# A change to a kernel

A Trainium2 kernel in raw Bass. Each change is traced through the code before it is run; then its result is given, and at the end why.

## The inputs

From the reference program:

~~~python
D_MODEL = 1024
BATCH = 1
SEQ = 512
DEPTH = 2
HEAD_DIM = 64
RET_HEADS = 4
RET_DK = 64
RET_DV = 128
DIL_HEADS = 4
SB_HEADS = 4
MIX_WIDTH = RET_HEADS * RET_DV + DIL_HEADS * HEAD_DIM + SB_HEADS * HEAD_DIM
IN_SIZES = (RET_HEADS * RET_DK, RET_HEADS * RET_DK, RET_HEADS * RET_DV, RET_HEADS * RET_DV,
            DIL_HEADS * HEAD_DIM, DIL_HEADS * HEAD_DIM, DIL_HEADS * HEAD_DIM,
            SB_HEADS * HEAD_DIM, SB_HEADS * HEAD_DIM, SB_HEADS * HEAD_DIM)
IN_WIDTH = sum(IN_SIZES)
D_FF = 2816
BLOCK = 128
RET_CHUNK = 128
WINDOWS = (128, 512, 2048)
DILATIONS = (1, 4, 16)
ROPE_THETA = 10000.0
ALPHA = (2.0 * DEPTH) ** 0.25
BETA = (8.0 * DEPTH) ** -0.25
LN_EPS = 1e-5
GN_EPS = 1e-6
FFN_RES = 0.5
N_MOD = 9
ROT_DIM = HEAD_DIM // 4
ROPE_THETA_2 = 500000.0
A_HEADS = (D_MODEL // 2) // (2 * HEAD_DIM)
B_HEADS = (D_MODEL // 2) // HEAD_DIM
KV_LORA = D_MODEL // 4
IDX_HEADS = 4
IDX_DIM = 64
TOPK_MAX = 256
QBLOCK = 128
C_WIDTH = D_MODEL // 2
CONV_W = 3
def setup_inputs(seed=0):
    out = dict(first_inputs(seed))
    for name, value in second_inputs(seed + 1).items():
        if name != "x":
            out[name + "_2"] = value
    return out
def setup_inputs(seed=0):
    import zlib
    import numpy as np
    out = dict(_drawn_inputs(seed))
    spreads = {}
    factors = {'g_xattn_2': 8.0,
     'g_mem_2': 5.845,
     'gq_x_2': 8.0,
     'gk_x_2': 8.0,
     'lam_q1_2': 6.734,
     'lam_q2_2': 6.533,
     'g_kv_b_2': 5.274,
     'gq_b_2': 8.0,
     'gk_b_2': 8.0,
     'g_kidx_2': 3.614,
     'pool_scale_2': 3.533}
    for name, (base, spread) in spreads.items():
        noise = np.random.default_rng([zlib.crc32(name.encode()), seed]).standard_normal(out[name].shape)
        drawn = base * np.exp(spread * noise) if base else spread * noise
        out[name] = __import__('jax').numpy.asarray(drawn.astype(out[name].dtype))
    for name, factor in factors.items():
        out[name] = (out[name] * factor).astype(out[name].dtype)
    return out
~~~

## The kernel

This version passes the check below. Parts that the changes do not touch are left out, as marked.

~~~python
from contextlib import ExitStack
import numpy as np
import concourse.bass as bass
from concourse import mybir
F32 = mybir.dt.float32
F32R = mybir.dt.float32r
I32 = mybir.dt.int32
ALU = mybir.AluOpType
ACT = mybir.ActivationFunctionType
AXX = mybir.AxisListType.X
P = 128
S = 512
D = 1024
NT = D // P
# ... lines 15 to 18 left out
TWO_PI = 6.283185307179586
C1 = 6.28125
C2 = float(np.float32(TWO_PI - C1))
C3 = float(np.float32(TWO_PI - C1 - C2))
PI_LOW = float(np.nextafter(np.float32(np.pi), np.float32(0)))
# ... lines 24 to 46 left out
class Queue:
# ... lines 48 to 50 left out
    def __call__(self, waits, fn, sig=True, sem=None):
# ... lines 52 to 56 left out
        if sig and sem is None:
# ... lines 58 to 70 left out
    def done(self, *tokens):
        self.w = list(tokens)
        self.busy = False
# ... lines 74 to 78 left out
    def get(self, first=None):
        for _ in self.slots:
            i = self.i % len(self.slots)
            s = self.slots[i]
            self.i += 1
            if not s.busy and i < (first or len(self.slots)):
                break
        assert not s.busy
        s.busy = True
        return s
class Prog:
    def __init__(self, nc, dram, out, plan, mem, tag):
        self.nc, self.dram, self.out, self.plan, self.tag = nc, dram, out, plan, tag
# ... lines 92 to 100 left out
        self.HH = mem["HH"]
        self.HL = mem["HL"]
# ... lines 103 to 107 left out
        self.C = mem["C"]
# ... lines 109 to 118 left out
        self.POSI = mem["POSI"]
        self.COS2 = mem["COS2"]
        self.SIN2 = mem["SIN2"]
        self.c1 = mem["c1"]
        self.c2 = mem["c2"]
        self.c2n = mem["c2n"]
# ... lines 125 to 127 left out
        self.one = mem["one"]
# ... lines 129 to 134 left out
        self.col1024 = mem["col1024"]
        self.col256 = mem["col256"]
        self.col128 = mem["col128"]
# ... lines 138 to 140 left out
        self.banks = Ring([b[:, :] for b in self.psum[0:6]])
        self.held = Ring([b[:, :] for b in self.psum[6:8]])
        self.tmp = Ring([self.TMP[:, i, :] for i in range(self.TMP.shape[1])])
# ... lines 144 to 155 left out
        self.base = []
        self.fill = []
        self.hfree = []
        self.ada_acc, self.ada_sum = None, None
        self.every, self.since = 0, 0
        self.bg, self.active, self.depth, self.spare = [], [], 5, 0
    def alloc(self, ctx, name, shape, dt=F32):
        self.nalloc += 1
        return ctx.enter_context(self.nc.sbuf_tensor(f"{name}_{self.tag}{self.nalloc}", shape, dt))
    def more_tmp(self, ctx, n):
        t = self.alloc(ctx, "xt", [P, n, S])
        new = [Slot(t[:, i, :]) for i in range(n)]
        for x in new:
            x.w = self.base
        self.tmp.slots.extend(new)
        return new
    def less_tmp(self, new):
        assert not any(x.busy for x in new)
        self.tmp.slots = [x for x in self.tmp.slots if x not in new]
    def barrier(self):
        self.base = [(q.key, q.n) for q in (self.pe, self.act, self.dve, self.pool) if q.n]
    def load(self, key, dst, src, waits=()):
        n = self.ndma.get(key, 0) + 1
        self.ndma[key] = n
        self.sp(list(waits), lambda e: e.dma_start(dst, src), sem=key)
        return (key, 16 * n)
# ... lines 182 to 184 left out
        name, idx, raw = self.plan[j]
        src = self.dram[name][idx]
# ... lines 187 to 191 left out
        name, idx, raw = self.plan[j]
# ... lines 193 to 195 left out
        src, wh, wl = self.STAGE[:, slot, 0:n], self.WH[:, ws, 0:n], self.WL[:, ws, 0:n]
# ... lines 197 to 206 left out
    def take(self, name, idx, raw=False):
        j = self.taken
        self.taken += 1
        self.order.append((name, idx, raw))
        if self.plan is None:
            a = self.WH[:, 0, :]
            if raw:
                return j, self.STAGE[:, 0, :], [], 0
            self.ada_step()
            return j, a, a, [], 0
        assert self.plan[j] == (name, idx, raw)
        if raw:
            return j, self.STAGE[:, j % self.NS, :], self.landed[j], 0
        done = 0
        for i in range(max(j, self.nsplit), len(self.plan)):
            if i > j:
                done += 1
            if done > self.NW - 1 or i >= j + self.NS:
                break
            if self.plan[i][2]:
                if i > j:
                    done -= 1
                continue
            if i > j and (i not in self.landed):
                break
            if i >= self.nsplit:
                self.split(i)
                self.nsplit = i + 1
        wh, wl, toks, ws = self.split_of[j]
        self.ada_step()
        return j, wh, wl, toks, ws
    def release(self, ch, token):
        if self.ada_sum:
            self.ada_sum()
            self.ada_sum = None
        if self.plan is not None:
            self.wslot[ch[-1]] = [token]
# ... lines 244 to 247 left out
    def mm(self, waits, out, lhsT, rhs, start=True, stop=True, sig=False):
        return self.pe(waits, lambda e: e.matmul(out, lhsT, rhs, start=start, stop=stop,
                                                 skip_group_check=True), sig=sig)
    def mm3(self, waits, out, ah, al, bh, bl, start, stop, sig=False):
        self.mm(waits, out, ah, bh, start, False)
        self.mm([], out, ah, bl, False, False)
        return self.mm([], out, al, bh, False, stop, sig)
    def feat(self, ch, kt, nc_, t, X, xt, N=S, M=P, off=None):
        _, wh, wl, toks, _ = ch
        whv = wh[:, 0:kt * nc_].rearrange("p (k n) -> p k n", k=kt)
        wlv = wl[:, 0:kt * nc_].rearrange("p (k n) -> p k n", k=kt)
        a = t * P if off is None else off
        b = self.banks.get()
        for k in range(kt):
            tok = self.mm3([toks, xt[k], b.w], b.ap[0:M, 0:N], whv[:, k, a:a + M], wlv[:, k, a:a + M],
                           X[0][:, k, 0:N], X[1][:, k, 0:N], k == 0, k == kt - 1, sig=(k == kt - 1))
            if k % 4 == 3:
                self.tick()
        return b, tok
    def feat2(self, ch, kt, X, xt, eager=False, N=S):
        if not eager:
            for t in range(2):
                yield self.feat(ch, kt, 256, t, X, xt, N)
            return
        _, wh, wl, toks, _ = ch
        whv = wh[:, 0:kt * 256].rearrange("p (k n) -> p k n", k=kt)
        wlv = wl[:, 0:kt * 256].rearrange("p (k n) -> p k n", k=kt)
        bs = [self.banks.get(), self.banks.get()]
        tok = [None, None]
        for k in range(kt):
            for t in range(2):
                tok[t] = self.mm3([toks, xt[k], bs[t].w], bs[t].ap[:, 0:N], whv[:, k, t * P:(t + 1) * P],
                                  wlv[:, k, t * P:(t + 1) * P], X[0][:, k, 0:N], X[1][:, k, 0:N],
                                  k == 0, k == kt - 1, sig=(k == kt - 1))
            if k % 2 == 1:
                self.tick()
        yield bs[0], tok[0]
        yield bs[1], tok[1]
    def toks(self, ch, kt, nc_, tiles, X, xt, cols=None, n=None, view=None):
        _, wh, wl, toks, _ = ch
# ... lines 288 to 300 left out
    def parts(self, hi, lo, src, waits, lo_on=None, free=()):
        th = self.act([waits, list(free)], lambda e: e.activation(hi, src, ACT.Copy))
        q = lo_on or self.pool
        tl = q([waits, th, list(free)], lambda e: e.tensor_tensor(lo, src, hi.bitcast(F32), ALU.subtract))
        return [th, tl]
    def stat(self, b, col, step, src, tok, rhs, start, stop, n=1, tiles=4):
        for i in range(tiles):
            t = self.mm([tok, b.w], b.ap[:, i * step + col:i * step + col + n], src[:, i * P:(i + 1) * P],
                        rhs, start if i == 0 else False, stop, sig=(i == tiles - 1))
        return t
    def rsqrt(self, src, n, eps, waits):
        y = self.yr.get()
        d, v, u, a, g, yy = self.dve, self.NV[:, 0:n], self.NU[:, 0:n], self.NA[:, 0:n], self.NG[:, 0:n], y.ap[:, 0:n]
        t = d([waits, (d.key, d.n)], lambda e: e.tensor_scalar(v, src, eps, None, ALU.add))
        read = t
        t = d([t], lambda e: e.tensor_scalar(u, v.bitcast(I32), 1, None, ALU.logical_shift_right))
        t = d([t, y.w], lambda e: e.tensor_scalar(yy.bitcast(I32), u, -1.0, float(0x5F3759DF), ALU.mult, ALU.add))
        for _ in range(3):
            t = d([t], lambda e: e.tensor_tensor(a, yy, yy, ALU.mult))
            t = d([t], lambda e: e.scalar_tensor_tensor(g, a, -0.5, v, ALU.mult, ALU.mult))
            t = d([t], lambda e: e.scalar_tensor_tensor(yy, g, 1.5, yy, ALU.add, ALU.mult))
        return y, t, read
    def spread(self, y, cols, tok, ring=None, tiles=4):
        b = (ring or self.banks).get()
        for i in range(tiles):
            c = cols[i]
            t = self.mm([tok, b.w], b.ap[:, i * P:(i + 1) * P], y[:, c:c + 1].to_broadcast([P, P]),
                        self.ident, sig=(i == tiles - 1))
        return b, t
# ... lines 330 to 333 left out
        ch = self.take("w_ada", l * 36 + c, raw=True)
# ... lines 335 to 338 left out
        ts, last = self.ada_rows(w, c, acc, ch[2])
# ... lines 340 to 344 left out
    def ada_rows(self, w, c, acc, loaded):
# ... lines 346 to 356 left out
        ts = self.dve(t, lambda e: e.tensor_tensor(a0, a0, a1, ALU.add))
# ... lines 358 to 372 left out
        dst, bias = self.MOD[:, at:at + 2 * n], self.vec("b_ada", at, 2 * n)
# ... lines 374 to 412 left out
    def vec(self, name, i=0, n=1):
        at = VEC[name][0] + i
        return self.VEC[:, at:at + n]
# ... lines 416 to 423 left out
        self.ht = self.to_h(lambda n: [t, tsh, self.x_t[n]], s.ap, sh)
# ... lines 425 to 429 left out
        ht, prev = [], None
# ... lines 431 to 446 left out
        g, tg = self.mod(l, which)
# ... lines 448 to 460 left out
    def layer_norm(self, l, idx, mean, nxt):
        gain, beta = self.vec("ln_gain", l * 24 + idx * 8, 8), self.vec("ln_bias", l * 24 + idx * 8, 8)
        s = self.small.get()
        A, B, AG, AB = (s.ap[:, 8 * i:8 * i + 8] for i in range(4))
# ... lines 465 to 474 left out
        acc, ta = mean.w
# ... lines 476 to 478 left out
        rd, sq = [], []
# ... lines 480 to 498 left out
        y, t, read = self.rsqrt(var.ap[:, 0:4], 4, 1e-5, [tv])
# ... lines 500 to 523 left out
        tv = None
# ... lines 525 to 532 left out
        sq[n][1] = eng([t, u], lambda e: e.tensor_tensor(q.ap, q.ap, r.ap, ALU.add))
        r.done(sq[n][1])
    def rms_norm(self, name, l, sums=None, meanwhile=None):
        if sums is None:
            sums = Slot(None)
            self.square_of(sums, range(NT))
        acc, ta = sums.w
        st = self.held.get()
        tv = self.stat(st, 0, 1, acc.ap, ta, self.col1024, True, True)
        acc.done(tv)
        y, t, read = self.rsqrt(st.ap[:, 0:4], 4, 1e-6, [tv])
        st.done(read)
        if meanwhile:
            meanwhile[0]()
        b, tb = self.spread(y.ap, range(4), t)
        y.done(tb)
        self.ht = []
        for n in range(NT):
            x, g, q = self.XR[:, n, :], self.vec(name, l * 8 + n), self.tmp.get()
            t = self.dve([tb, q.w, self.x_t[n], self.vec_t], lambda e: e.scalar_tensor_tensor(q.ap, x, g, b.ap, ALU.mult, ALU.mult))
            self.ht.append(self.parts(self.HH[:, n, :], self.HL[:, n, :], q.ap, [t],
                                      self.dve if n % 2 else self.pool, self.hfree))
            q.done(*self.ht[n])
        b.done(t)
        if meanwhile:
            meanwhile[1]()
    def ffn(self, kind, names, l, groups, update, mean):
        H = (self.HH, self.HL)
        self.barrier()
        base = self.base
        sums = Slot(None)
        with ExitStack() as ctx:
            A = [(self.alloc(ctx, "ah", [P, 8, S], F32R), self.alloc(ctx, "al", [P, 8, S], F32R)) for _ in range(2)]
# ... lines 566 to 618 left out
        self.barrier()
# ... lines 620 to 644 left out
    def project_out(self, name, idx0, kt, nc_, Y, yt, update, mean):
        sums, done = Slot(None), []
        per = nc_ // P
        for c in range(NT // per):
            ch = self.take(name, idx0 + c)
            for t in range(per):
                b, tok = self.feat(ch, kt, nc_, t, Y, yt)
                update(per * c + t, b, tok)
                done.append(per * c + t)
            self.release(ch, tok)
            if mean:
                last = c == NT // per - 1
                f = self.mean_of if mean == "ln" else self.square_of
                f(sums, done if last else done[:-2])
                done = done[-2:]
        self.hfree = [tok]
        return sums
    def copy_out(self, dst, b, tok, waits=(), scale=None, q=None, src=None):
        src = b.ap if src is None else src
        q = q or self.act
        if q is self.act:
            if scale is None:
                t = q([tok, list(waits)], lambda e: e.activation(dst, src, ACT.Copy))
            else:
                t = q([tok, list(waits)], lambda e: e.activation(dst, src, ACT.Copy, scale=scale))
        else:
            t = q([tok, list(waits)], lambda e: e.tensor_copy(dst, src))
        return t
    def rope(self, x, tok, perm, cos, sin, ctok=()):
# ... lines 674 to 693 left out
    def until(self, ready):
        while not ready():
            self.tick()
    def pipeline(self, units=()):
        self.bg.extend(units)
        while self.bg or self.active:
            self.tick()
    def softmax_rows(self, src, n, bias, tok, extra=(), mask_from=None):
        q, sm = self.tmp.get(), self.small.get()
        e_, mx, nm, sm_, rc = q.ap[:, 0:n], sm.ap[:, 0:1], sm.ap[:, 1:2], sm.ap[:, 2:3], sm.ap[:, 3:4]
        if bias is not None:
            t = self.dve([tok, q.w, sm.w, list(extra)], lambda e: e.tensor_tensor_reduce(
                e_, src.ap[:, 0:n], bias, 1.0, -3e38, ALU.add, ALU.max, mx))
            src.done(t)
            t = self.dve([t], lambda e: e.tensor_scalar(nm, mx, -1.0, None, ALU.mult))
            t = self.act([t], lambda e: e.activation(e_, e_, ACT.Exp, bias=nm, accum_out=sm_))
        else:
            t = self.dve([tok, sm.w], lambda e: e.tensor_reduce(mx, src.ap[:, 0:n], AXX, ALU.max))
            t = self.dve([t], lambda e: e.tensor_scalar(nm, mx, -1.0, None, ALU.mult))
            t = self.act([t, q.w], lambda e: e.activation(e_, src.ap[:, 0:n], ACT.Exp, bias=nm, accum_out=sm_))
# ... lines 714 to 719 stand in the diff
        yield
        e_, rc = q.ap[:, 0:n], sm.ap[:, 3:4]
        t = self.dve([t], lambda e: e.reciprocal(rc, sm.ap[:, 2:3]))
        t = self.dve([t], lambda e: e.tensor_scalar(e_, e_, rc, None, ALU.mult))
        sm.done(t)
        yield
        b = self.banks.get()
        for j in range(n // P):
            tt = self.pe([t, b.w], lambda e, j=j: e.transpose(b.ap[:, j * P:(j + 1) * P], e_[:, j * P:(j + 1) * P], self.ident),
                         sig=(j == n // P - 1))
        q.done(tt)
        p = self.tmp.get()
        t = self.act([tt, p.w], lambda e: e.activation(p.ap[:, 0:n], b.ap[:, 0:n], ACT.Copy))
        b.done(t)
        yield
        o = out()
        for j in range(n // P):
            to = self.mm([t, o.w, extra], osl(o), V(j), p.ap[:, j * P:(j + 1) * P], j == 0, j == n // P - 1,
                         sig=(j == n // P - 1))
        p.done(to)
        if last:
            finish(o, to)
def consts():
# ... lines 743 to 773 left out
    c1 = {}
    t = np.arange(S, dtype=f)
    for name, freq in (("ret", 1.0 / (10000.0 ** np.linspace(0.0, 1.0, 32))),
                       ("dil", 1.0 / (10000.0 ** (np.arange(0, 64, 2) / 64)))):
        ang = (t[None, :] * freq.astype(f)[:, None]).astype(f).astype(np.float64)
        c1[name + "_cos"] = np.tile(np.cos(ang), (4, 1)).astype(f)
        c1[name + "_sin"] = np.tile(np.sin(ang), (4, 1)).astype(f)
# ... lines 781 to 792 left out
    c2 = {"sel": sel, "count": ct}
# ... lines 794 to 801 left out
def first_mixer(p, l):
    H = (p.HH, p.HL)
    p.barrier()
    base = p.base
    with ExitStack() as ctx:
        RQ, RK = p.alloc(ctx, "rq", [P, 2, S]), p.alloc(ctx, "rk", [P, 2, S])
        RV, RG = p.alloc(ctx, "rv", [P, 4, S]), p.alloc(ctx, "rg", [P, 4, S])
        DQ, DK, DV = p.alloc(ctx, "dq", [P, 2, S]), p.alloc(ctx, "dk", [P, 2, S]), p.alloc(ctx, "dv", [P, 4, 256])
        SQ, SK, SV = p.alloc(ctx, "sq", [P, 2, S]), p.alloc(ctx, "sk", [P, 2, S]), p.alloc(ctx, "sv", [P, 4, 256])
        NK = p.alloc(ctx, "nk", [P, 2, 1280])
        extra = p.more_tmp(ctx, 3)
        yt = [None] * 8
        kept = {}
        tk = {}
        p.dve([p.c1_t], lambda e: e.nop(), sig=False)
        def fproj(idx, dst, key, scale=None, eager=False, after=None):
# ... lines 818 to 836 left out
        def keep(n, o, to, dst, waits=()):
            t = p.copy_out(dst, o, to, waits)
# ... lines 839 to 844 left out
        def sb_unit(h, j, cell):
# ... lines 846 to 879 left out
            to = p.mm([t, o.w, tk["sv"]], o.ap[r, j * P:S], SV[:, j, 64 * h:64 * h + 64], a, j == 3, j == 0, sig=True)
# ... lines 881 to 892 left out
        def ret_unit(h, j, cell):
# ... lines 894 to 904 left out
            to = p.mm([t, o.w, tk["rv"]], o.ap[:, j * P:S], RV[:, j, h * P:(h + 1) * P], q.ap[:, 0:n], j == 0, j == 3, sig=True)
# ... lines 906 to 911 left out
        def ret_norm():
            yield
            yield
            st = p.held.get()
# ... lines 916 to 922 left out
            st = p.held.get()
            prev = None
            for h in range(5):
                if h < 4:
                    dst, to = oh[h]
                    b, tb = p.spread(y.ap, [4 * i + h for i in range(4)], t)
# ... lines 929 to 933 left out
                if prev is not None:
                    q0, ts0 = prev
                    tv = p.stat(st, h - 1, 4, q0.ap, ts0, p.col128, True, True)
# ... lines 937 to 940 left out
            y, t, read = p.rsqrt(st.ap[:, 0:16], 16, 1e-6, [tv])
            st.done(read)
            yield
            for h in range(4):
                dst, to = oh[h]
                b, tb = p.spread(y.ap, [4 * i + h for i in range(4)], t)
                g = RG[:, h, :]
                tg = p.pool([tk["rg"][h], to], lambda e: e.tensor_tensor(g, dst, g, ALU.mult))
                td = p.dve([tb, tg], lambda e: e.tensor_tensor(g, g, b.ap, ALU.mult))
                b.done(td)
                kept[h] = (g, td)
                yield
            y.done(tb)
        def ret_units():
            for h in range(4):
                cell = []
                for j in range(4):
                    yield ret_unit(h, j, cell)
            yield ret_norm()
        def dil_units():
            for pr in range(2):
                cell = []
                def out(cell=cell):
                    if not cell:
                        cell.append(p.held.get())
                    return cell[0]
                for i in range(4):
                    for c in range(2):
                        n = (i + 1) * P
                        r = slice(64 * c, 64 * c + 64)
# ... lines 971 to 977 stand in the diff
        fproj(10, SK, "sk")
        tproj(11, SV, 0, "sv")
        p.bg.extend(sb_units())
        fproj(0, RQ, "rq")
        fproj(1, RK, "rk")
        roped(RQ, "rq", "ret")
        roped(RK, "rk", "ret")
        tproj(2, RV, 0, "rv")
        tproj(3, RV, 256, "rv")
        p.bg.extend(ret_units())
        tk["rg"] = []
        for c in range(2):
            ch = p.take("w_in", l * 12 + 4 + c)
            for t, (b, tok) in enumerate(p.feat2(ch, 8, H, p.ht)):
                dst = RG[:, 2 * c + t, :]
                tk["rg"].append(p.act([tok, base], lambda e: e.activation(dst, b.ap, ACT.Silu)))
                b.done(tk["rg"][-1])
            p.release(ch, tok)
        fproj(6, DQ, "dq", 0.125)
        fproj(7, DK, "dk")
        roped(DQ, "dq", "dil")
        roped(DK, "dk", "dil")
        last = tproj(8, DV, 0, "dv")
        p.hfree = [last]
        p.pipeline(dil_units())
        for i, n in enumerate((6, 7, 0, 1, 2, 3, 4, 5)):
            src, t = kept[n]
            yt[n] = p.parts(p.HH[:, n, :], p.HL[:, n, :], src, [t], (p.pool, p.dve)[i % 2], p.hfree)
        s, ts = p.gate(l, 5, 1.0)
# ... lines 1007 to 1009 left out
    p.barrier()
    return r
def even_mixer(p):
    H = (p.HH, p.HL)
    p.barrier()
    base = p.base
    with ExitStack() as ctx:
        QA, KA, VA = (p.alloc(ctx, n, [P, 4, S]) for n in ("qa", "ka", "va"))
        QB, KB, VB = (p.alloc(ctx, n, [P, 4, S]) for n in ("qb", "kb", "vb"))
        QI, KI = p.alloc(ctx, "qi", [P, 2, S]), p.alloc(ctx, "ki", [P, S])
        BM = p.alloc(ctx, "bm", [P, 1152])
        RT = p.alloc(ctx, "rt", [32, S])
        WI = p.alloc(ctx, "wi", [P, 4, 4])
        ST = p.alloc(ctx, "stt", [P, 4, 16])
        more = p.more_tmp(ctx, 1)
        p.spare, p.depth = 4, 6
        p.dve([p.c2_t, p.rope_t, p.lam_t], lambda e: e.nop(), sig=False)
        raw = {}
        st_t, st_free = [], []
        rt_free = list(base)
        pend = []
        def flush(col=p.blk, n=2):
# ... lines 1032 to 1036 left out
            for k, (q, ts, c) in enumerate(pend):
                tv = p.stat(b, c - c0, w, q.ap, ts, col, True, True, n=n)
# ... lines 1039 to 1049 left out
        def fproj(idx, dst, key, col, stat=True, eager=False):
# ... lines 1051 to 1060 left out
        def group(n, tiles):
            y, t, read = p.rsqrt(ST[:, :, 0:n], 4 * n, 1e-6, list(st_t))
# ... lines 1063 to 1074 left out
            for k in range(len(tiles) + 1):
                if k < len(tiles):
                    x, g, tok, put = tiles[k]
                    b = p.banks.get()
                    tb = p.mm([t_rt, b.w, p.c2_t], b.ap, p.c2("sel")[0:n, k * P:(k + 1) * P], RT[0:n, :], sig=True)
# ... lines 1080 to 1091 left out
        ch = p.take("w_kiwi", 0)
        b, tok = p.feat(ch, 8, 132, 0, H, p.ht)
        t_ki = p.copy_out(KI[:, :], b, tok, base)
        squared(b, tok, 0)
        b, tok = p.toks(ch, 8, 132, [0, 1, 2, 3], H, p.ht, cols=(128, 4))
# ... lines 1097 to 1100 left out
        ch = p.take("w_in_e", 7)
        flush()
        p.bg.append(group(2, [(KI[:, :], p.vec("g_kidx"), t_ki, putter(ki_t, 0))]))
        for t, (b, tok) in enumerate(p.feat2(ch, 8, H, p.ht)):
# ... lines 1105 to 1109 left out
        bm_t = [None] * 4
# ... lines 1111 to 1143 left out
        tg = p.dve([small.w, p.vec_t], lambda e: e.tensor_scalar(small.ap[:, 0:1], p.vec("gq_a"), 0.125, None, ALU.mult))
        tg = p.dve([tg], lambda e: e.tensor_scalar(small.ap[:, 1:2], p.vec("gq_b"), 0.125, None, ALU.mult))
        for i, (X, key) in enumerate(((QA, "qa"), (KA, "ka"))):
            for c in range(2):
                fproj(2 * i + c, [X[:, 2 * c, :], X[:, 2 * c + 1, :]], (key, c), 8 * i + 4 * c)
        qa, ka, qb, kb = ([None] * 4 for _ in range(4))
# ... lines 1150 to 1165 left out
        def a_unit(h, i, cell):
# ... lines 1167 to 1197 left out
            for j in range(i + 1):
                to = p.mm([t, o.w, va], o.ap[:, i * P:(i + 1) * P], VA[:, j, h * P:(h + 1) * P], pt.ap[:, j * P:(j + 1) * P],
# ... lines 1200 to 1216 left out
        def compressed():
            b = p.banks.get()
            for i in range(4):
                for k in range(2):
                    tv = p.mm([sq[k][1], b.w], b.ap[:, i:i + 1], sq[k][0].ap[:, i * P:(i + 1) * P],
# ... lines 1222 to 1225 left out
            y, t, read = p.rsqrt(b.ap[:, 0:4], 4, 1e-6, [tv])
            b.done(read)
            yield
            b, tb = p.spread(y.ap, range(4), t)
# ... lines 1230 to 1239 left out
        held = []
# ... lines 1241 to 1243 left out
        p.hfree = [last]
# ... lines 1245 to 1248 left out
        ch = p.take("w_kv_up", 0)
# ... lines 1250 to 1260 left out
        vb = []
# ... lines 1262 to 1267 left out
        p.hfree = [tok]
        yt = [None] * 8
        def a_norm():
            sg = p.small.get()
            tg = p.dve([sg.w], lambda e: e.tensor_scalar(sg.ap[:, 0:1], p.vec("g_sub_a"), 0.8, None, ALU.mult))
            st = p.banks.get()
            for h in range(4):
# ... lines 1275 to 1278 left out
                tv = p.stat(st, h, 4, q.ap, ts, p.col128, True, True)
                q.done(tv)
            y, t, read = p.rsqrt(st.ap[:, 0:16], 16, 1e-6, [tv])
            st.done(read)
            yield
            for h in range(4):
                dst, to = o_raw[h]
                b, tb = p.spread(y.ap, [4 * i + h for i in range(4)], t)
                td = p.dve([tb, to, tg, tv], lambda e: e.scalar_tensor_tensor(dst, dst, sg.ap[:, 0:1], b.ap, ALU.mult, ALU.mult))
                b.done(td)
                yt[h] = p.parts(p.HH[:, h, :], p.HL[:, h, :], dst, [td], p.pool, p.hfree)
                yield
            y.done(tb)
            sg.done(td)
        def emit(n, o, to):
            yt[n] = p.parts(p.HH[:, n, :], p.HL[:, n, :], o.ap, [to], p.dve, p.hfree)
            o.done(*yt[n])
        def b_units():
            for pr in range(4):
                cell = []
                def out(cell=cell):
                    if not cell:
                        cell.append(p.held.get())
                    return cell[0]
                for i in range(4):
                    for c in range(2):
                        n = (i + 1) * P
                        r = slice(64 * c, 64 * c + 64)
                        bias = p.causal[:, 384:S] if i == 0 else BM[:, bm_at[i]:bm_at[i] + n]
# ... lines 1308 to 1314 stand in the diff
        p.bg.append(a_norm())
        p.bg.append(lambda: kb[3] and bm_t[3])
        p.pipeline(b_units())
# ... lines 1318 to 1327 stand in the diff
    base = p.base
    with ExitStack() as ctx:
        GB, GC = p.alloc(ctx, "gb", [P, 4, S]), p.alloc(ctx, "gc", [P, 4, S])
        U = p.alloc(ctx, "u", [P, 4, S + 2])
        Z = p.alloc(ctx, "z", [P, 4, S + 16])
        SA, SB = p.alloc(ctx, "sa", [P, S + 16]), p.alloc(ctx, "sbb", [P, S + 16])
        tz = p.pool([base], lambda e: e.memset(U[:, :, 0:2], 0.0))
        tz2 = p.pool([base], lambda e: e.memset(Z[:, :, 0:16], 0.0))
        tz3 = p.pool([base], lambda e: e.memset(SA[:, 0:16], 0.0))
        tz4 = p.pool([base], lambda e: e.memset(SB[:, 0:16], 0.0))
        zt = [tz, tz2, tz3, tz4]
        gb, gc, u, zd = [], [], [], []
        for i in range(8):
            ch = p.take("w_in_o", i)
            for t, (b, tok) in enumerate(p.feat2(ch, 8, H, p.ht, i == 0)):
                n = 2 * (i % 2) + t
                if i < 2:
                    gb.append(p.copy_out(GB[:, n, :], b, tok, base))
                    b.done(gb[-1])
                elif i < 4:
                    gc.append(p.copy_out(GC[:, n, :], b, tok, base))
# ... lines 1349 to 1356 left out
        p.hfree = [tok]
        yt = [None] * 8
# ... lines 1359 to 1366 left out
        ch = p.take("w_pool", 0)
        pv = []
        prev = list(zt)
        for g, wd in enumerate((2, 4, 8, 16)):
            src, t, k = Z[:, g, :], zd[g], 1
            bufs = [SA[:, :], SB[:, :]]
            while k < wd:
                dst = bufs[0]
                t = p.dve([t, prev], lambda e, dst=dst, src=src, k=k: e.tensor_tensor(
                    dst[:, 16:S + 16], src[:, 16:S + 16], src[:, 16 - k:S + 16 - k], ALU.add))
                src, bufs, k = dst, bufs[::-1], 2 * k
            q = p.tmp.get()
            t1 = p.dve([t, q.w], lambda e, q=q, src=src, wd=wd: e.tensor_scalar(q.ap, src[:, 16:S + 16], 1.0 / wd, None, ALU.mult))
            t1 = p.dve([t1, p.c2_t], lambda e, q=q, src=src, g=g: e.tensor_tensor(
                q.ap[:, 0:16], src[:, 16:32], p.c2("count")[:, g * 16:(g + 1) * 16], ALU.mult))
            prev = [t1]
            t1 = p.dve([t1], lambda e, q=q, g=g: e.tensor_tensor(q.ap, q.ap, Z[:, g, 16:S + 16], ALU.subtract))
            hi, lo = p.HH[:, 4 + g, :], p.HL[:, 4 + g, :]
            pt = p.parts(hi, lo, q.ap, [t1], p.dve, p.hfree)
            q.done(*pt)
            _, wh, wl, toks, _ = ch
            b = p.banks.get()
            tok = p.mm3([toks, pt, b.w], b.ap, wh[:, g * P:(g + 1) * P], wl[:, g * P:(g + 1) * P], hi, lo, True, True, sig=True)
            q = p.tmp.get()
            t = p.act([tok, q.w], lambda e, q=q, b=b, g=g: e.activation(q.ap, b.ap, ACT.Identity, scale=p.vec("pool_scale", g)))
            b.done(t)
# ... lines 1393 to 1402 stand in the diff
    M = 256
    with ExitStack() as ctx:
# ... lines 1405 to 1496 stand in the diff
                        cell.append(p.held.get())
# ... lines 1498 to 1536 stand in the diff
    b = p.banks.get()
    tb = p.mm([t, b.w], b.ap[:, 0:2], p.one[0:64, :].to_broadcast([64, P]), s.ap[0:64, 0:2], sig=True)
    t = p.act([tb], lambda e: e.activation(s.ap[:, 2:4], b.ap[:, 0:2], ACT.Exp))
    b.done(t)
    t = p.dve([t], lambda e: e.tensor_tensor(s.ap[:, 4:5], s.ap[:, 3:4], s.ap[:, 2:3], ALU.subtract))
    p.lam_t = p.dve([t], lambda e: e.tensor_scalar(p.LAM[:, 0:1], s.ap[:, 4:5], -(0.8 - 0.6), None, ALU.add))
    s.done(p.lam_t)
def whole(p):
    p.mod_t = {}
    p.vec_t = p.load("vec", p.VEC[:, :], p.dram["vecs"])
    p.cond_t = p.act([p.vec_t], lambda e: e.activation(p.COND[:, :], p.vec("c", 0, 8), ACT.Silu))
    tx = p.ada_first(8)
    p.pe([p.cc_t], lambda e: e.nop(), sig=False)
    p.dve([p.cc_t, p.vec_t], lambda e: e.nop(), sig=False)
# ... lines 1551 to 1555 left out
    for l in range(2):
        gt = {}
        def gated(which):
            def update(n, b, tok):
                if which not in gt:
                    gt[which] = p.gate(l, which, 0.5)
                p.update_gated(n, b, tok, *gt[which])
            return update
        p.every = 2
        mean = p.ffn("swiglu", ffn1, l, FFN_GROUPS, gated(2), "ln")
        gt[2][0].done(p.x_t[7])
        p.layer_norm(l, 0, mean, (l, 3, 4))
        p.every = 1
# ... lines 1569 to 1587 stand in the diff
        p.load("out", p.out[:, n, :], p.XR[:, n, :], [p.x_t[n]])
    p.sp([("out", 16 * NT)], lambda e: e.nop(), sig=False)
def build(nc, dram, out, tables):
    ctx = ExitStack()
    with ctx:
        def sb(name, shape, dt=F32):
            return ctx.enter_context(nc.sbuf_tensor("s_" + name, shape, dt))
        (cc, ccw), (c1, c1w), (c2, c2w) = tables
        mem = {"NS": 3, "NW": 2}
        mem["psum"] = [ctx.enter_context(nc.psum_tensor(f"ps{i}", [P, S], F32)) for i in range(8)]
        mem["XR"] = sb("xr", [P, NT, S])
        mem["HH"], mem["HL"] = sb("hh", [P, NT, S], F32R), sb("hl", [P, NT, S], F32R)
        mem["STAGE"] = sb("stage", [P, 3, 2048])
        mem["WH"], mem["WL"] = sb("wh", [P, 2, 2048], F32R), sb("wl", [P, 2, 2048], F32R)
        mem["TMP"] = sb("tmp", [P, 6, S])
        mem["CC"] = CC = sb("cc", [P, cc.shape[1]])
        mem["C"] = C = sb("c", [P, c1.shape[1]])
        mem["VEC"] = sb("vec", [P, NVEC])
# ... lines 1606 to 1620 left out
        mem["sems"] = {k: ctx.enter_context(nc.semaphore("q_" + k)) for k in SEMS}
# ... lines 1622 to 1632 left out
def kernel(**inputs):
# ... lines 1634 to 1654 left out
    put("w_out_e", [_tiles(a["w_out_e_2"][0], 256)])
    put("w_in_o", [_tiles(a["w_in_o_2"][0], 256)])
    put("w_pool", [a["w_pool_2"][0].transpose(1, 0, 2).reshape(1, P, 512)])
    put("w_out_o", [_tiles(a["w_out_o_2"][0], 256)])
    put("wq_x", [_tiles(a["wq_x_2"][l], 256) for l in range(2)])
    put("wkv_x", [_tiles(a["wkv_x_2"][l], 256) for l in range(2)])
# ... lines 1661 to 1682 left out
    dram = {}
    for name, v in arr.items():
        dram[name] = nc.dram_tensor(f"in_{name}", v.shape, _mybir.dt.from_np(v.dtype), kind="ExternalInput").ap()
# ... lines 1686 to 1690 left out
~~~

## The check

Each version is built for the chip and then run in the instruction-level simulator with its race detector on. The run must end, and the outputs must be finite and agree with the reference within bounds. A version can fail by a data race, a semaphore race, a deadlock, NaN or inf, wrong values, a read of memory that it has not written, or a refusal by the build. The simulator fills memory that was never written with NaN and refuses most reads of bytes that still belong to an earlier tile.

## Change 1, to the kernel above

~~~diff
--- before.py
+++ after.py
@@ -714,6 +714,7 @@
             src.done(t)
         return q, sm, t
     def attend(self, Q, K, V, lo, i, n, bias, extra, out, osl, first, last, finish):
+        extra = extra()
         b = self.banks.get()
         tok = self.mm([extra, b.w], b.ap[:, 0:n], Q, K, sig=True)
         q, sm, t = self.softmax_rows(b, n, bias, tok, extra)
@@ -971,7 +972,7 @@
                         yield p.attend(
                             DQ[r, pr, i * P:(i + 1) * P], DK[r, pr, 0:n],
                             lambda j, pr=pr, c=c: DV[:, j, 64 * (2 * pr + c):64 * (2 * pr + c) + 64],
-                            0, i, n, p.c1("dil_mask")[:, 384 - i * P:S], [tk["dq"], tk["dk"], tk["dv"], p.c1_t], out,
+                            0, i, n, p.c1("dil_mask")[:, 384 - i * P:S], lambda: [tk["dq"], tk["dk"], tk["dv"], p.c1_t], out,
                             lambda o, r=r, i=i: o.ap[r, i * P:(i + 1) * P], i == 0, i == 3 and c == 1,
                             lambda o, to, pr=pr: keep(4 + pr, o, to, DQ[:, pr, :]))
         fproj(9, SQ, "sq", 0.125, eager=True)
@@ -1308,7 +1309,7 @@
                         yield p.attend(
                             QB[r, pr, i * P:(i + 1) * P], KB[r, pr, 0:n],
                             lambda j, pr=pr, c=c: VB[:, j, 64 * (2 * pr + c):64 * (2 * pr + c) + 64],
-                            0, i, n, bias, [qb[pr], kb[pr], vb, bm_t[i]], out,
+                            0, i, n, bias, lambda pr=pr, i=i: [qb[pr], kb[pr], vb, bm_t[i]], out,
                             lambda o, r=r, i=i: o.ap[r, i * P:(i + 1) * P], i == 0, i == 3 and c == 1,
                             lambda o, to, pr=pr: emit(4 + pr, o, to))
         p.bg.append(lambda: len(o_raw) == 4)
@@ -1318,10 +1319,7 @@
         small.done(*qa, *qb)
         p.less_tmp(more)
         p.spare, p.depth = 0, 5
-        p.barrier()
-        r = p.project_out("w_out_e", 0, 8, 256, H, yt, p.update_plain, "rms")
-    p.barrier()
-    return r
+    return yt
 def odd_mixer(p):
     H = (p.HH, p.HL)
     p.barrier()
@@ -1393,10 +1391,8 @@
             yt[4 + g] = p.parts(hi, lo, q.ap, [t], p.dve)
             q.done(*yt[4 + g])
         p.release(ch, tok)
-        r = p.project_out("w_out_o", 0, 8, 256, H, yt, p.update_plain, "rms")
-    p.barrier()
-    return r
-def cross(p, l, sums):
+    return yt
+def cross(p, l, name, yt):
     H = (p.HH, p.HL)
     p.barrier()
     base = p.base
@@ -1405,92 +1401,96 @@
         MT = p.alloc(ctx, "mt", [P, 8, M])
         MH, ML = p.alloc(ctx, "mh", [P, 8, M], F32R), p.alloc(ctx, "ml", [P, 8, M], F32R)
         QX, KX, VX = p.alloc(ctx, "qx", [P, 4, S]), p.alloc(ctx, "kx", [P, 4, M]), p.alloc(ctx, "vx", [P, 2, S])
+        more = p.more_tmp(ctx, 6)
         tl = p.load("mem", MT[:, :, :], p.dram["memT"], base)
-        st = p.held.get()
-        for k in range(8):
-            q = p.tmp.get()
-            ts = p.act([tl, q.w], lambda e, q=q, k=k: e.activation(q.ap[:, 0:M], MT[:, k, :], ACT.Square))
-            tv = p.stat(st, 0, 1, q.ap, ts, p.col1024, k == 0, k == 7, tiles=2)
-            q.done(tv)
-        y, t, read = p.rsqrt(st.ap[:, 0:2], 2, 1e-6, [tv])
-        st.done(read)
-        b, tb = p.spread(y.ap, range(2), t, tiles=2)
-        y.done(tb)
         mt = []
-        for k in range(8):
-            g = p.vec("g_mem", l * 8 + k)
-            q = p.tmp.get()
-            t = p.dve([tb, tl, q.w], lambda e, k=k, g=g, q=q, b=b: e.scalar_tensor_tensor(
-                q.ap[:, 0:M], MT[:, k, :], g, b.ap[:, 0:M], ALU.mult, ALU.mult))
-            mt.append(p.parts(MH[:, k, :], ML[:, k, :], q.ap[:, 0:M], [t], p.pool if k % 2 else p.dve, base))
-            q.done(*mt[k])
-        b.done(t)
-        stk = p.held.get()
-        kr = []
-        for c in range(2):
-            ch = p.take("wkv_x", l * 4 + c)
-            for t in range(2):
-                n = 2 * c + t
-                b, tok = p.feat(ch, 8, 256, t, (MH, ML), mt, N=M)
-                kr.append(p.copy_out(KX[:, n, :], b, tok, base, src=b.ap[:, 0:M]))
+        def memory():
+            sq = []
+            for k in range(8):
                 q = p.tmp.get()
-                ts = p.act([tok, q.w], lambda e, q=q, b=b: e.activation(q.ap[:, 0:M], b.ap[:, 0:M], ACT.Square))
+                ts = p.act([tl, q.w], lambda e: e.activation(q.ap[:, 0:M], MT[:, k, :], ACT.Square))
+                if not sq:
+                    sq = [q, ts]
+                else:
+                    a, ta = sq
+                    sq[1] = p.pool([ts, ta], lambda e: e.tensor_tensor(a.ap[:, 0:M], a.ap[:, 0:M], q.ap[:, 0:M], ALU.add))
+                    q.done(sq[1])
+                if k % 2:
+                    yield
+            b = p.banks.get()
+            tv = p.stat(b, 0, 1, sq[0].ap, sq[1], p.col1024, True, True, tiles=2)
+            sq[0].done(tv)
+            yield
+            y, t, read = p.rsqrt(b.ap[:, 0:2], 2, 1e-6, [tv])
+            b.done(read)
+            yield
+            b, tb = p.spread(y.ap, range(2), t, tiles=2)
+            y.done(tb)
+            for k in range(8):
+                q = p.tmp.get()
+                t = p.dve([tb, tl, q.w], lambda e: e.scalar_tensor_tensor(
+                    q.ap[:, 0:M], MT[:, k, :], p.vec("g_mem", l * 8 + k), b.ap[:, 0:M], ALU.mult, ALU.mult))
+                mt.append(p.parts(MH[:, k, :], ML[:, k, :], q.ap[:, 0:M], [t], p.pool, base))
+                q.done(*mt[k])
+                if k % 2:
+                    yield
+            b.done(t)
+        def head_norm(X, n, heads, sq, raw, gain, out):
+            w, nt = len(heads), n // P
+            yield
+            b = p.banks.get()
+            for i, (q, ts) in enumerate(sq):
+                tv = p.stat(b, i, w, q.ap, ts, p.col128, True, True, tiles=nt)
+                q.done(tv)
+            y, t, read = p.rsqrt(b.ap[:, 0:w * nt], w * nt, 1e-6, [tv])
+            b.done(read)
+            yield
+            yield
+            for i, h in enumerate(heads):
+                b, tb = p.spread(y.ap, [w * j + i for j in range(nt)], t, tiles=nt)
+                out[h] = p.dve([tb, raw[i]], lambda e: e.scalar_tensor_tensor(
+                    X[:, h, :], X[:, h, :], gain, b.ap[:, 0:n], ALU.mult, ALU.mult))
+                b.done(out[h])
+            y.done(tb)
+        def tiles_of(ch, X, xt, dst, n0, n, eager=False):
+            raw, sq = [], []
+            for t, (b, tok) in enumerate(p.feat2(ch, 8, X, xt, eager, N=n)):
+                raw.append(p.copy_out(dst[:, n0 + t, :], b, tok, base, src=b.ap[:, 0:n]))
+                q = p.tmp.get()
+                ts = p.act([tok, q.w], lambda e: e.activation(q.ap[:, 0:n], b.ap[:, 0:n], ACT.Square))
                 b.done(ts)
-                tvk = p.stat(stk, n, 4, q.ap, ts, p.col128, True, True, tiles=2)
-                q.done(tvk)
+                sq.append((q, ts))
             p.release(ch, tok)
-        vx = []
-        for c in range(2):
+            return raw, sq, tok
+        def kproj(c):
+            raw, sq, _ = tiles_of(p.take("wkv_x", l * 4 + c), (MH, ML), mt, KX, 2 * c, M)
+            p.bg.append(head_norm(KX, M, [2 * c, 2 * c + 1], sq, raw, p.vec("gk_x", l), kx))
+        def vproj(c):
             ch = p.take("wkv_x", l * 4 + 2 + c)
             b, tok = p.toks(ch, 8, 256, [0, 1], (MH, ML), mt)
             vx.append(p.copy_out(VX[:, :, 256 * c:256 * c + 256], b, tok, base, src=b.ap.rearrange("p (a n) -> p a n", a=2)))
             b.done(vx[-1])
             p.release(ch, tok)
-        y, t, read = p.rsqrt(stk.ap[:, 0:8], 8, 1e-6, [tvk])
-        stk.done(read)
-        kx = []
-        for n in range(4):
-            b, tb = p.spread(y.ap, [n, 4 + n], t, tiles=2)
-            kx.append(p.dve([tb, kr[n]], lambda e, n=n, b=b: e.scalar_tensor_tensor(
-                KX[:, n, :], KX[:, n, :], p.vec("gk_x", l), b.ap[:, 0:M], ALU.mult, ALU.mult)))
-            b.done(kx[-1])
-        y.done(tb)
-        p.rms_norm("g_xattn", l, sums)
-        stq = p.held.get()
-        qr = []
-        pend = []
-        for c in range(2):
-            ch = p.take("wq_x", l * 2 + c)
-            for t, (b, tok) in enumerate(p.feat2(ch, 8, H, p.ht, c == 0)):
-                n = 2 * c + t
-                qr.append(p.copy_out(QX[:, n, :], b, tok, base))
-                q = p.tmp.get()
-                ts = p.act([tok, q.w], lambda e, q=q, b=b: e.activation(q.ap, b.ap, ACT.Square))
-                b.done(ts)
-                pend.append((n, q, ts))
-            p.release(ch, tok)
-        p.hfree = [tok]
-        for n, q, ts in pend:
-            tvq = p.stat(stq, n, 4, q.ap, ts, p.col128, True, True)
-            q.done(tvq)
-        y, t, read = p.rsqrt(stq.ap[:, 0:16], 16, 1e-6, [tvq])
-        stq.done(read)
         sg = p.small.get()
         tg = p.dve([sg.w], lambda e: e.tensor_scalar(sg.ap[:, 0:1], p.vec("gq_x", l), 128.0 ** -0.5, None, ALU.mult))
-        qx = []
-        for n in range(4):
-            b, tb = p.spread(y.ap, [4 * i + n for i in range(4)], t)
-            qx.append(p.dve([tb, qr[n], tg], lambda e, n=n, b=b: e.scalar_tensor_tensor(
-                QX[:, n, :], QX[:, n, :], sg.ap[:, 0:1], b.ap, ALU.mult, ALU.mult)))
-            b.done(qx[-1])
-        y.done(tb)
-        sg.done(qx[-1])
-        yt = [None] * 4
+        def qproj(c):
+            raw, sq, tok = tiles_of(p.take("wq_x", l * 2 + c), H, p.ht, QX, 2 * c, S, c == 0)
+            p.hfree = [tok]
+            p.bg.append(head_norm(QX, S, [2 * c, 2 * c + 1], sq, [[r, tg] for r in raw], sg.ap[:, 0:1], qx))
+        kx, qx, vx = [None] * 4, [None] * 4, []
+        p.bg.append(memory())
+        sums = p.project_out(name, 0, 8, 256, H, yt, p.update_plain, "rms")
+        p.until(lambda: len(mt) == 8)
+        kproj(0)
+        p.rms_norm("g_xattn", l, sums, (lambda: kproj(1), lambda: vproj(0)))
+        qproj(0)
+        vproj(1)
+        yt, kept = [None] * 4, {}
         def emit(n, o, to):
-            yt[n] = p.parts(p.HH[:, n, :], p.HL[:, n, :], o.ap, [to], p.dve, p.hfree)
-            o.done(*yt[n])
-        def units():
-            for h in range(4):
+            kept[n] = p.copy_out(QX[:, n, :], o, to)
+            o.done(kept[n])
+        def units(heads):
+            for h in heads:
                 cell = []
                 def out(cell=cell):
                     if not cell:
@@ -1498,39 +1498,49 @@
                     return cell[0]
                 for i in range(4):
                     yield p.attend(QX[:, h, i * P:(i + 1) * P], KX[:, h, :],
-                                   lambda j, h=h: VX[:, j, h * P:(h + 1) * P], 0, i, M, None, [qx[h], kx[h], vx], out,
+                                   lambda j, h=h: VX[:, j, h * P:(h + 1) * P], 0, i, M, None, lambda h=h: [qx[h], kx[h], vx], out,
                                    lambda o, i=i: o.ap[:, i * P:(i + 1) * P], i == 0, i == 3,
                                    lambda o, to, h=h: emit(h, o, to))
-        p.pipeline(units())
+        p.bg.append(lambda: qx[1] and kx[3])
+        p.bg.extend(units((0, 1)))
+        qproj(1)
+        p.bg.append(lambda: qx[3])
+        p.pipeline(units((2, 3)))
+        for n in range(4):
+            yt[n] = p.parts(p.HH[:, n, :], p.HL[:, n, :], QX[:, n, :], [kept[n]], p.dve, p.hfree)
+        sg.done(*qx)
+        p.less_tmp(more)
         r = p.project_out("wo_x", l * 2, 4, 512, H, yt, p.update_plain, "rms")
     p.barrier()
     return r
 def rope_tables(p):
-    q = [p.tmp.get() for _ in range(3)]
-    ang, n, r = (x.ap for x in q)
-    w = [x.w for x in q]
-    tr = p.load("misc", p.POSI, p.dram["positions"], p.base)
-    t = p.dve([tr, w], lambda e: e.tensor_copy(r[0:1, :], p.POSI))
+    ang, n = p.C[:, 2816:3328], p.C[:, 3328:3840]
+    base = p.base
+    tr = p.load("misc", p.POSI, p.dram["positions"], base)
+    t = p.dve([tr, base], lambda e: e.tensor_copy(n[0:1, :], p.POSI))
+    yield
     b = p.banks.get()
-    tb = p.mm([t, b.w, p.cc_t], b.ap, p.one[0:1, :].to_broadcast([1, P]), r[0:1, :], sig=True)
+    tb = p.mm([t, b.w, p.cc_t], b.ap, p.one[0:1, :].to_broadcast([1, P]), n[0:1, :], sig=True)
+    yield
     ta = p.dve([tb], lambda e: e.tensor_scalar(ang, b.ap, p.inv, None, ALU.mult))
     b.done(ta)
-    toks = []
+    p.rope_t = []
     t = ta
-    for dst, shift in ((p.SIN2, 0.0), (p.COS2, 0.25)):
+    for r, shift in ((p.SIN2, 0.0), (p.COS2, 0.25)):
         t = p.dve([t], lambda e: e.tensor_scalar(n, ang, 1.0 / TWO_PI, shift, ALU.mult, ALU.add))
         t = p.dve([t], lambda e: e.tensor_scalar(n, n, MAGIC, None, ALU.add))
+        yield
         t = p.dve([t], lambda e: e.tensor_scalar(n, n, -MAGIC, None, ALU.add))
-        t = p.dve([t] + toks, lambda e: e.scalar_tensor_tensor(r, n, -C1, ang, ALU.mult, ALU.add))
+        t = p.dve([t], lambda e: e.scalar_tensor_tensor(r, n, -C1, ang, ALU.mult, ALU.add))
+        yield
         t = p.dve([t], lambda e: e.scalar_tensor_tensor(r, n, -C2, r, ALU.mult, ALU.add))
         t = p.dve([t], lambda e: e.scalar_tensor_tensor(r, n, -C3, r, ALU.mult, ALU.add))
-        t = p.dve([t], lambda e, shift=shift: e.tensor_scalar(r, r, shift * TWO_PI, PI_LOW, ALU.add, ALU.min))
+        yield
+        t = p.dve([t], lambda e: e.tensor_scalar(r, r, shift * TWO_PI, PI_LOW, ALU.add, ALU.min))
         t = p.dve([t], lambda e: e.tensor_scalar(r, r, -PI_LOW, None, ALU.max))
-        ts = p.act([t, p.base], lambda e, dst=dst: e.activation(dst, r, ACT.Sin))
-        toks.append(ts)
-    for x in q:
-        x.done(*toks)
-    p.rope_t = toks
+        yield
+        p.rope_t.append(p.act([t], lambda e: e.activation(r, r, ACT.Sin)))
+        yield
     s = p.small.get()
     lv = p.vec("lam", 0, 4)
     t = p.dve([s.w], lambda e: e.tensor_tensor(s.ap[0:64, 0:2], lv[0:64, 0:2], lv[0:64, 2:4], ALU.mult))
@@ -1569,19 +1579,21 @@
         mean = first_mixer(p, l)
         p.every = 2
         p.layer_norm(l, 1, mean, (l, 6, 7))
+        if l == 1:
+            p.barrier()
+            p.c2_t = p.load("c2", p.C[:, 1024:1024 + p.c2n], p.dram["c2"], p.base)
+            p.bg.append(rope_tables(p))
         mean = p.ffn("swiglu", ffn2, l, FFN_GROUPS, gated(8), "ln")
         gt[8][0].done(p.x_t[7])
         p.layer_norm(l, 2, mean, (1, 0, 1) if l == 0 else None)
     assert not p.fill
-    p.barrier()
-    p.c2_t = p.load("c2", p.C[:, 1024:1024 + p.c2n], p.dram["c2"], p.base)
-    rope_tables(p)
+    p.pipeline()
     mlp = {"up": "w_up", "down": ["down_m0", "down_m1", "down_m2", "down_m3"], "n_up": 16}
     sums = None
     for l in range(2):
         p.rms_norm("g_mix", l, sums)
-        sums = even_mixer(p) if l == 0 else odd_mixer(p)
-        sums = cross(p, l, sums)
+        yt = even_mixer(p) if l == 0 else odd_mixer(p)
+        sums = cross(p, l, ("w_out_e", "w_out_o")[l], yt)
         p.rms_norm("g_mlp", l, sums)
         sums = p.ffn("relu2", mlp, l, MLP_GROUPS, p.update_plain, "rms" if l == 0 else None)
     for n in range(NT):
~~~

### Trace

1. The diff, in order:
 - `attend`: `extra = extra()` runs at the unit's first step; the dilated and B callers pass lambdas.
 - `even_mixer`/`odd_mixer`: lose `project_out` and the closing barrier, and return `yt`.
 - `cross`: takes `name, yt`; adds `more_tmp(ctx, 6)`, background generators `memory` and `head_norm`, helpers `tiles_of`, `kproj`, `vproj`, `qproj`, two gates, and head outputs kept in QX.
 - `rope_tables`: becomes a generator, with scratch in `p.C[:, 2816:3840]` and results built in SIN2/COS2.
 - `whole`: the c2 load and the rope tables move to before the last swiglu FFN.

2. Does every `attend` caller pass a callable? The printed callers are the dilated units, the B units and `cross`; all three pass lambdas. `pr`, `i` and `h` are bound as defaults; `tk`, `qb`, `vb`, `qx`, `kx` and `vx` are containers. Evaluation at first step can only see tokens at least as recent as before. Closed.

3. What did the removed barriers order? The mixers' buffers are freed on `return yt` while instructions may be in flight. `cross` opens with `p.barrier()` before it allocates, so `base` holds the latest PE, ACT, DVE and Pool counts. First writers of the new buffers: the MT load waits on `base`; `parts` into MH/ML gets `base` as `free`; `copy_out` to QX, KX and VX gets `base`; the new tmp slots get `x.w = self.base`. `yt` lives in HH/HL, which are not freed, and `project_out` waits on `xt[k]`. Nothing freed is touched early.

4. Space in `cross`: MT, MH, ML and QX are 8 KiB each, KX and VX 4 KiB each, and six tmp slots 12 KiB, 52 KiB in all. The FFN's A buffers alone take 64 KiB at the same nesting level. Fits.

5. `memory`. k=0 keeps `[q, ts]`; k=1 adds on Pool, waiting on ACT's `ts` and on `ta`; k=7 ends the chain the same way. All operands are SBUF, legal for Pool. `stat` with tiles=2 writes columns 0 and 1; only the first matmul has start. The Trainium skill's PSUM page says that clears the bank's bits, so column 1 overwrites. `rsqrt` takes 2 columns, `spread` columns 0 and 1. `mt` fills by k=7, and `p.until(lambda: len(mt) == 8)` precedes `kproj(0)`, so no short list is indexed. MH/ML tokens are waited on through `xt[k]`.

6. `head_norm`. For K: w=2, nt=2; stat i writes columns 0+i and 2+i, and `spread` reads `[w * j + i]` = 0,2 and 1,3. For Q: nt=4, eight columns, i=1 reads 1,3,5,7. Does the second `stat`, with start, destroy the first? It clears bits, not data, and neither accumulates later. The DVE scaling waits for `raw[i]`, the ACT copy into X, and for Q also `tg`. The square's tmp stays busy until its stat. Indices agree.

7. `tiles_of` sets `b.done(ts)` with the copy of the same bank issued earlier on ACT. The PSUM page gives ScalarE's queue as strict FIFO, and the square follows the copy on that queue, so `ts` stands for both reads. Closed.

8. Closures without defaults (`q`, `b`, `k`, `r`, `shift`): are they read late? `rms_norm` and the RG loop already use unbound loop variables whose late reading would give wrong results, so functions are consumed at the call. The new `r` in the rope loop is safe.

9. Gates and order. The list is memory, K norms, Q norm 0, then `qx[1] and kx[3]`, units of heads 0 and 1, Q norm 1, `qx[3]`, units of heads 2 and 3. Every norm stands before the gate that needs it, so no gate waits on work behind it. `vx` has both tokens before the first gate is appended.

10. `emit` copies the head's output over `QX[:, h, :]`. May a score matmul still read it? It waits for `to`, the last PV matmul of block i=3; all four score matmuls of head h were issued on PE before it, and the TensorE page says matmuls complete in program order. Q norm 1 touches tiles 2 and 3 only, disjoint from heads 0 and 1. The final `parts` writes HH after `p.hfree`, the last matmul of `qproj(1)`, and waits on `kept[n]`.

11. Ring pressure. A unit holds no bank across a yield, since the scores and transposes are released in the same step; `memory` holds one and eager `feat2` two of six. tmp has twelve slots; norms hold two each and five units one each, and earlier norms drain during projection ticks. The sizes of `yr` and `small` are in left-out lines. `less_tmp` runs after `pipeline`, which empties the work, and `rms_norm` has released the sum.

12. `whole`. At l=1 the first mixer, last reader of c1, has drained; `p.barrier()` precedes the c2 load, which waits on `p.base`. `sel` needs 8 tiles of 128 for 16 stat rows, 1024 columns, and `count` 64: if `sel` is no wider than that, columns 1024 to 2112, below 2816. The width of c1 is in left-out lines: four 512-wide tables and `dil_mask` make 2560, and the remainder cannot be formed. With `sel` of that width, no overlap with the load follows from the visible names.

13. `rope_tables` reads `p.base` at its first tick, equal or later than that barrier. DVE writes `n[0:1, :]` after `[tr, base]`; the matmul waits for it; `ang` is written after `tb`; each later DVE step waits for the previous one, which also covers overwriting `n`. In the second pass ACT touches SIN2 alone while DVE writes COS2. The in-place Sin waits on the DVE clamp. `rope_t` and `lam_t` are set by the time `p.pipeline()` returns, before `even_mixer` reads them. One bank is held over a yield inside the FFN, whose own bank count lies in left-out lines.

14. `take` order: generators take no weights, so the recorded plan follows the straight code, including `kproj(1)` and `vproj(0)` inside `rms_norm`. `hfree` from `project_out` guards the HH rewrite there.

15. No fault was met. The riskiest new access is the overwrite of `QX[:, n, :]` by `emit`, closed by its wait on `to` with in-order PE completion; residual doubt lies in ring sizes and C's width. The forecast is a pass.

Verdict before the run: it passes the check (chance of passing: 82 in 100).

### Result

The version passed the check.

## Why change 1 passed

A near version failed with a data race:

~~~text
RaceCondition: Single-core race (core 0)
READ(qx_b58) without proper synchronization with prior op WRITE(qx_b58) which is DVE instruction #2574, but this READ is only synchronized with DVE instructions through #2572.
Prior Instruction I-21609 : DVE TensorScalarPtr wait:S[q_pe]>=1012 out=[dt.float32@qx_b58_set:[[2048, 128], [1, 512]]] in=[dt.float32@qx_b58_set:[[2048, 128], [1, 512]], dt.float32@s_sm_set+64:[[256, 128], [1, 1]], dt.float32@ps4_set:[[512, 128], [1, 512]]] op0=AluOpType.mult reverse0=False op1=AluOpType.mult reverse1=False apply_transpose=False is_tensor_scalar_addr=False is_scalar_tensor_tensor=True is_tensor_tensor_scan=False negate_second_output=False  update:S[q_dve]++1
[cut]
~~~

From that version to this one:

~~~diff
--- before.py
+++ after.py
@@ -715,4 +715,5 @@
         return q, sm, t
     def attend(self, Q, K, V, lo, i, n, bias, extra, out, osl, first, last, finish):
+        extra = extra()
         b = self.banks.get()
         tok = self.mm([extra, b.w], b.ap[:, 0:n], Q, K, sig=True)
@@ -972,5 +973,5 @@
                             DQ[r, pr, i * P:(i + 1) * P], DK[r, pr, 0:n],
                             lambda j, pr=pr, c=c: DV[:, j, 64 * (2 * pr + c):64 * (2 * pr + c) + 64],
-                            0, i, n, p.c1("dil_mask")[:, 384 - i * P:S], [tk["dq"], tk["dk"], tk["dv"], p.c1_t], out,
+                            0, i, n, p.c1("dil_mask")[:, 384 - i * P:S], lambda: [tk["dq"], tk["dk"], tk["dv"], p.c1_t], out,
                             lambda o, r=r, i=i: o.ap[r, i * P:(i + 1) * P], i == 0, i == 3 and c == 1,
                             lambda o, to, pr=pr: keep(4 + pr, o, to, DQ[:, pr, :]))
@@ -1309,5 +1310,5 @@
                             QB[r, pr, i * P:(i + 1) * P], KB[r, pr, 0:n],
                             lambda j, pr=pr, c=c: VB[:, j, 64 * (2 * pr + c):64 * (2 * pr + c) + 64],
-                            0, i, n, bias, [qb[pr], kb[pr], vb, bm_t[i]], out,
+                            0, i, n, bias, lambda pr=pr, i=i: [qb[pr], kb[pr], vb, bm_t[i]], out,
                             lambda o, r=r, i=i: o.ap[r, i * P:(i + 1) * P], i == 0, i == 3 and c == 1,
                             lambda o, to, pr=pr: emit(4 + pr, o, to))
@@ -1498,5 +1499,5 @@
                 for i in range(4):
                     yield p.attend(QX[:, h, i * P:(i + 1) * P], KX[:, h, :],
-                                   lambda j, h=h: VX[:, j, h * P:(h + 1) * P], 0, i, M, None, [qx[h], kx[h], vx], out,
+                                   lambda j, h=h: VX[:, j, h * P:(h + 1) * P], 0, i, M, None, lambda h=h: [qx[h], kx[h], vx], out,
                                    lambda o, i=i: o.ap[:, i * P:(i + 1) * P], i == 0, i == 3,
                                    lambda o, to, h=h: emit(h, o, to))
~~~

The weak place is the head units in `cross`. `self.bg` is a plain list, so `p.bg.extend(units((0, 1)))` exhausts `units` at once. Every `p.attend(...)` argument is therefore evaluated there, although each unit's body runs later. At that moment `head_norm` for Q may only be queued: `kx, qx, vx = [None] * 4, [None] * 4, []` still holds `None`, while `vx` is a shared list.

In the near version, `[qx[h], kx[h], vx]` froze that `None`. The gate `lambda: qx[1] and kx[3]` delayed the unit, but it orders only when code is emitted and puts no semaphore wait on an instruction. The message fits: the prior write is the DVE `TensorScalarPtr` #2574 on `qx_b58` with scalar `s_sm_set+64`, the `QX[:, h, :]` scaling. Its output has no offset, so it is head 0. The read knew DVE only through #2572. The reader is cut off; likely it is the score matmul in `attend`.

Now `extra = extra()` runs at the unit's first step, past the gate, and collects the real token. In the kernel before the change, straight code filled `qx` and `kx` before `p.pipeline(units())`.

The deciding rule comes from the code: a token must be read after it is stored. The message confirms the lost wait.

On a chip. No chip run of this version is shown, and a pass in the simulator leaves that open.

The trace in hindsight. The forecast was right. Steps 2 and 9 decide it: "extra = extra()" runs at the first step, and every norm precedes its gate. What they leave out is that `extend` empties `units` immediately, so the lambda is what keeps the wait; "at least as recent as before" closes the step without that danger. Recounted: 52 KiB in `cross`, 64 KiB for the FFN pairs and twelve tmp slots all hold. Step 8 infers how functions are consumed, step 11 leaves `yr` and `small` unseen, step 12 assumes `sel`'s width and leaves C's, and step 13 leaves the FFN's bank count. The pass settles these doubts for this build in the simulator.

To carry over. When units are queued ahead of the work that fills their tokens, check when each wait list is evaluated: extending a list with a generator evaluates the arguments at once, and a gate on emission does not put the wait back.
